# A change to a kernel

A Trainium2 kernel in Tile. Each change is traced through the code before it is run; then its result is given, and at the end why.

## The inputs

From the reference program:

~~~python
D_MODEL = 1024
BATCH = 1
SEQ = 256
DEPTH = 2
N_MIXERS = 2
N_Q_HEADS = 8
N_KV_HEADS = 2
HEAD_DIM = D_MODEL // N_Q_HEADS
Q_PER_KV = N_Q_HEADS // N_KV_HEADS
ROT_DIM = HEAD_DIM // 4
ROPE_THETA = 500000.0
WINDOW = 128
BLOCK = 128
D_RNN = 3 * D_MODEL // 2
N_RNN_BLOCKS = 16
RNN_BLOCK_W = D_RNN // N_RNN_BLOCKS
CONV_W = 4
CONV_LEFT = 2
LRU_C = 8.0
D_FF = 4 * D_MODEL
DN_ALPHA = (2.0 * DEPTH) ** 0.25
DN_BETA = (8.0 * DEPTH) ** -0.25
LN_EPS = 1e-5
ADA_INIT = 0.5
N_ATTN_LAYERS = (DEPTH + N_MIXERS - 1) // N_MIXERS
N_RNN_LAYERS = DEPTH // N_MIXERS
DEPTH_2 = 1
GRID_W = 64
CTX_LEN = 256
D_HY = D_MODEL // 4
D_HG = D_MODEL // 2
D_FN = D_MODEL // 4
D_MIX = D_HY + D_HG + D_FN
HY_ORDER = 2
HY_SHORT_CONV = 3
HY_BANDS = 16
HY_EMB_DIM = 1 + 2 * HY_BANDS
HY_FILTER_HIDDEN = 64
HY_DECAY_TARGET = 1e-2
HY_FAST_DECAY_PCT = 0.3
HY_SLOW_DECAY_PCT = 1.5
D_HY_PROJ = (HY_ORDER + 1) * D_HY
HG_HEAD_DIM = 128
HG_HEADS = D_HG // HG_HEAD_DIM
HG_CHUNK = 64
FN_GROUPS = 4
def setup_inputs(seed=0):
    out = dict(first_inputs(seed))
    for name, value in second_inputs(seed + 1).items():
        if name != "x":
            out[name + "_2"] = value
    return out
def setup_inputs(seed=0):
    import zlib
    import numpy as np
    out = dict(_drawn_inputs(seed))
    spreads = {}
    factors = {'attn_sinks': 8.0,
     'rnn_conv_b': 3.234,
     'rnn_b_a': 31.35,
     'rnn_b_x': 27.615,
     'ctx_2': 25.58,
     'c_ctx_2': 8.0,
     'hy_conv_b_2': 4.297,
     'hy_filt_b1_2': 2.976,
     'hy_filt_b2_2': 2.761,
     'hy_bias_2': 2.977,
     'hg_norm_g_2': 2.816,
     'fn_b_2': 8.0,
     'fn_norm_g_2': 2.697,
     'hy_filt_freq_2': 2.799,
     'hy_norm_g_2': 4.267}
    for name, (base, spread) in spreads.items():
        noise = np.random.default_rng([zlib.crc32(name.encode()), seed]).standard_normal(out[name].shape)
        drawn = base * np.exp(spread * noise) if base else spread * noise
        out[name] = __import__('jax').numpy.asarray(drawn.astype(out[name].dtype))
    for name, factor in factors.items():
        out[name] = (out[name] * factor).astype(out[name].dtype)
    return out
~~~

## The kernel

This version passes the check below. Parts that the changes do not touch are left out, as marked.

~~~python
import math
from contextlib import ExitStack
import numpy as np
import concourse.bass as bass
import concourse.tile as tile
from concourse import mybir
from concourse._compat import with_exitstack
F32 = mybir.dt.float32
F32R = mybir.dt.float32r
I32 = mybir.dt.int32
AF = mybir.ActivationFunctionType
OP = mybir.AluOpType
AX = mybir.AxisListType
PSUM = bass.MemoryType.PSUM
D = 1024
# ... lines 16 to 24 left out
def _consts():
# ... lines 26 to 80 left out
    fl = np.concatenate([np.cos(tl), np.sin(tl)], 1)
    c["c_fl"] = np.ascontiguousarray(fl.reshape(2, 128, 512).transpose(1, 0, 2), dtype=f)
# ... lines 83 to 93 left out
    c["c_hyz"] = np.ascontiguousarray(z.T)
    d = np.linspace(math.log(1e-2) / 1.5, math.log(1e-2) / 0.3, 256, dtype=f)
    dec = np.exp(-tt * np.abs(d)[None, :]).astype(f)
    c["c_dec"] = np.ascontiguousarray(dec.reshape(2, 128, 256).transpose(1, 0, 2))
# ... lines 98 to 105 left out
class Stream:
    def __init__(self, tc, stage, parts, depth, ahead):
        self.tc, self.nc, self.stage, self.parts = tc, tc.nc, stage, parts
        self.depth, self.ahead = depth, ahead
# ... lines 110 to 115 stand in the diff
        self.items.append((tag, ap, False, fn))
    def load_to(self, n):
        while self.loaded < min(n, len(self.items)):
            i = self.loaded
            tag, ap, split, fn = self.items[i]
            t = self.stage.tile([128, 2048], F32, name="stg")
            dst = t[:, :int(np.prod(ap.shape[1:]))]
            if len(ap.shape) == 3:
                dst = dst.rearrange("p (a b) -> p a b", a=ap.shape[1])
            elif len(ap.shape) == 4:
                dst = dst.rearrange("p (a b c) -> p a b c", a=ap.shape[1], b=ap.shape[2])
            self.nc.sync.dma_start(dst, ap)
            self.t[i] = t
            self.loaded += 1
    def split_to(self, n):
        nc = self.nc
        while self.split < min(n, len(self.items)):
            i = self.split
            if self.items[i][2]:
                t = self.t.pop(i)
                parts = []
                with ExitStack() as es:
                    for ins in self.hold:
                        es.enter_context(self.tc.issue_after(ins))
                    self.hold = []
                    size = int(np.prod(self.items[i][1].shape[1:]))
                    for q in range(2):
                        sl = slice(1024 * q, min(1024 * q + 1024, size))
                        w = sl.stop - sl.start
                        h = self.parts.tile([128, 1024], F32R, name="wh")[:, :w]
                        l = self.parts.tile([128, 1024], F32R, name="wl")[:, :w]
                        nc.scalar.activation(h, t[:, sl], AF.Copy)
                        nc.vector.tensor_sub(l, t[:, sl], h.bitcast(F32))
                        parts.append((h, l))
                sh = self.items[i][1].shape
                self.hl[i] = Block(parts, sh[1], 2048 // sh[1])
            self.split += 1
    def step(self, ahead=None):
        ahead = self.ahead if ahead is None else ahead
        i = self.pos
        self.load_to(i + self.depth)
        k, n = i + 1, 0
        while k < len(self.items) and n < ahead and k < i + self.depth:
            n += self.items[k][2]
            k += 1
        self.split_to(k)
# ... lines 162 to 168 stand in the diff
        while True:
            got = self.step(ahead)
            if got is not None:
                assert got[0] == tag, (got[0], tag)
                return got[1]
    def split_ahead(self):
        k = self.pos
        while k < len(self.items) and not self.items[k][2]:
# ... lines 177 to 179 left out
    def drain(self):
        while self.pos < len(self.items) and self.items[self.pos][3] is not None:
            self.step()
@with_exitstack
def tile_model(ctx: ExitStack, tc: tile.TileContext, A, out, dbg=None):
    nc = tc.nc
    PE, V, SC, GP = nc.tensor, nc.vector, nc.scalar, nc.gpsimd
    cst = ctx.enter_context(tc.tile_pool(name="cst", bufs=1))
    stage = ctx.enter_context(tc.tile_pool(name="stage", bufs=NSTAGE))
    parts = ctx.enter_context(tc.tile_pool(name="parts", bufs=NPART))
    res = ctx.enter_context(tc.tile_pool(name="res", bufs=3))
    sml = ctx.enter_context(tc.tile_pool(name="sml", bufs=2))
    def dump(name, ap):
        if dbg and name in dbg:
            dst = dbg[name]
            nc.sync.dma_start(dst, ap)
    W = Stream(tc, stage, parts, NSTAGE, 1)
# ... lines 197 to 226 left out
    csil = cst.tile([128, 3, 8], F32, name="csil")
    for i, (dst, col) in enumerate(((cS, 0), (cS2, 0), (cS2, 1))):
        silu_col(csil[:, i], craw[:, i])
        V.tensor_copy(dst[:, :, col], csil[:, i])
    def newton_rsqrt(y, v, iters=3):
        n = v.shape[1]
        t = sml.tile([128, 8], F32, name="nwt")
        ti = sml.tile([128, 8], I32, name="nwi")
        V.tensor_scalar(ti[:, :n], v.bitcast(I32), 1, None, op0=OP.logical_shift_right)
        V.tensor_scalar(y.bitcast(I32), ti[:, :n], -1.0, float(0x5F3759DF), op0=OP.mult, op1=OP.add)
        for _ in range(iters):
# ... lines 238 to 240 left out
    def rsqrt_col(y, v, eps):
        t = sml.tile([128, 4], F32, name="rqt")
        ti = sml.tile([128, 1], I32, name="rqi")
# ... lines 244 to 247 left out
        for _ in range(3):
            V.scalar_tensor_tensor(t[:, 2:3], y, t[:, 1:2], y, op0=OP.mult, op1=OP.mult)
            V.scalar_tensor_tensor(y, t[:, 2:3], 1.5, y, op0=OP.add, op1=OP.mult)
    def mm3(o, a, b, first, last):
        (ah, al), (bh, bl) = a, b
        PE.matmul(o, ah, bh, start=first, stop=False)
        PE.matmul(o, ah, bl, start=False, stop=False)
        PE.matmul(o, al, bh, start=False, stop=last)
    pes = ExitStack()
    psA = pes.enter_context(tc.tile_pool(name="psA", bufs=4, space=PSUM))
    psB = pes.enter_context(tc.tile_pool(name="psB", bufs=3, space=PSUM))
    psC = pes.enter_context(tc.tile_pool(name="psC", bufs=1, space=PSUM))
    def accb():
        return psA.tile([128, 512], F32, name="acc")
    def gen():
        return psB.tile([128, 512], F32, name="gen")
# ... lines 264 to 269 stand in the diff
        def step(kc, last):
            def fn(t):
                if kc == 0:
                    st["ps"] = psC.tile([128, 512], F32, name="adaps")
                tv = t.rearrange("p (k g n) -> p k g n", k=nk, g=4)
                for j in range(nk):
                    k = kc * nk + j
                    for g in range(4):
# ... lines 278 to 286 stand in the diff
            W.fill(key, ap, step(kc, kc == 8 // nk - 1))
    ADP = {}
    def ada_fill_v(key, col, wv, c0, n, fin):
        st = {}
        nk = 512 // n
        def step(kc, last):
            def fn(t):
                if kc == 0:
                    st["acc"] = ADP["pool"].tile([128, 4 * n], F32, name="adav")
                acc = st["acc"]
                tv = t.rearrange("p (k m) -> p k m", k=nk)
                for j in range(nk):
                    k = kc * nk + j
                    if k == 0:
                        V.tensor_scalar(acc, tv[:, j, :], col[:, k:k + 1], None, op0=OP.mult)
# ... lines 302 to 308 stand in the diff
            W.fill(key, ap, step(kc, kc == 8 // nk - 1))
    def sum_cols(acc, n):
        ps = gen()
        pv = ps[:, 0:8 * n].rearrange("p (k s) -> p k s", k=8)
        for s in range(n):
            for k in range(8):
                PE.matmul(pv[:, k, s:s + 1], acc[:, 1024 * s + k:1024 * s + 1024:8], one, start=True, stop=True)
# ... lines 316 to 322 stand in the diff
            PE.matmul(ps, one.to_broadcast([128, 128]), acc[:, sl], start=True, stop=True)
            V.scalar_tensor_tensor(dst[:, sl], ps, float(add), dst[:, sl], op0=OP.add, op1=OP.add)
        return dst
    def to_cols(R, row):
        ps = gen()
        pv = ps[:, 0:16].rearrange("p (k s) -> p k s", k=8)
        for r in range(2):
            for k in range(8):
                PE.matmul(pv[64 * r:64 * r + 64, k, :], R[:, k::8], ident[:, 32 * r + row::64], start=True, stop=True)
        return pv
    def row_of(g):
# ... lines 334 to 340 stand in the diff
            for q in range(per):
                PE.matmul(ps[:, q * n:(q + 1) * n], row_of(groups[j * per + q]), R[:, :n],
                          start=True, stop=True)
            sl = slice(512 * j, 512 * j + 512)
            V.scalar_tensor_tensor(dst[:, sl], ps, float(add), dst[:, sl], op0=OP.add, op1=OP.add)
        return dst
    def ln_rows(pool, i, j):
        g = pool.tile([128, D], F32, name="lng", bufs=1)
        b = pool.tile([128, D], F32, name="lnb", bufs=1)
        for t, n in ((g, "ln_g"), (b, "ln_b")):
            v = A[n][i, j]
            GP.dma_start(t, bass.AP(tensor=v.tensor, offset=v.offset, ap=[[0, 128], [1, D]]))
        return g, b
    gbc = cst.tile([128, 3, 2, 8], F32, name="gbc")
    for n, (i, j) in enumerate(((0, 0), (0, 1), (1, 0))):
        GP.dma_start(gbc[:, n, 0, :], A["ln_g"][i, j].rearrange("(p k) -> p k", k=8))
        GP.dma_start(gbc[:, n, 1, :], A["ln_b"][i, j].rearrange("(p k) -> p k", k=8))
    adb = cst.tile([128, 4, 2, 8], F32, name="adb")
    for n in range(4):
        b = A["ada_b"][n // 2, n % 2]
        GP.dma_start(adb[:, n], b[0:2048].rearrange("(s p k) -> p s k", s=2, k=8))
    adb2 = cst.tile([128, 4, 8], F32, name="adb2")
    for n, o in enumerate((0, 1024, 3072, 4096)):
        GP.dma_start(adb2[:, n], A["ada_b_2"][0, o:o + 1024].rearrange("(p k) -> p k", k=8))
    MOD = {}
    def ada1(i, j):
        wv = A["ada_w"][i, j].rearrange("(p k) n -> p k n", k=8)
        bv = A["ada_b"][i, j]
        idx = 2 * i + j
        def fin_ss(R, v=False):
# ... lines 371 to 391 left out
    ADA1 = {(i, j): ada1(i, j) for i in range(2) for j in range(2)}
    ss2 = cst.tile([128, 6, 8], F32, name="ss2")
    def ada2(third):
        wv = A["ada_w_2"][0].rearrange("(p k) n -> p k n", k=8)
        bv = A["ada_b_2"][0]
        def fin(R):
            for row in range(2):
                pv = to_cols(R, row)
                V.tensor_add(ss2[:, 2 * row], pv[:, :, 0], adb2[:, 0])
                V.scalar_tensor_tensor(ss2[:, 2 * row + 1], pv[:, :, 1], 1.0, adb2[:, 1], op0=OP.add, op1=OP.add)
                V.tensor_mul(ss2[:, 2 * row + 1], ss2[:, 2 * row + 1], nr[:, 0])
        def fin_v(acc):
            if third == 1:
                MOD["g2"] = gate_sums(acc[:, 0:1024], 0.0, bv[2048:3072])
                pv = sum_cols(acc[:, 1024:2048], 1)
                V.tensor_add(ss2[:, 4], pv[:, :, 0], adb2[:, 2])
            else:
                MOD["g5"] = gate_sums(acc[:, 1024:2048], 0.0, bv[5120:6144])
                pv = sum_cols(acc[:, 0:1024], 1)
                V.scalar_tensor_tensor(ss2[:, 5], pv[:, :, 0], 1.0, adb2[:, 3], op0=OP.add, op1=OP.add)
                V.tensor_mul(ss2[:, 5], ss2[:, 5], nr[:, 1])
        if third:
            return lambda: ada_fill_v("ada", csil[:, 1], wv, 2048 * third, 512, fin_v)
        return lambda: ada_fill("ada", cS2, wv, 0, 512, fin)
# ... lines 416 to 420 left out
    def collect(jobs):
        keep, W.items = W.items, []
        for j in jobs:
            j()
        got, W.items = W.items, keep
        return got
    def spread(n_main, emit, fl):
        done = 0
        for i in range(n_main):
            emit(i)
            want = len(fl) * (i + 1) // n_main
# ... lines 432 to 456 stand in the diff
        W.add("attn_out", wo[:, 2 * m:2 * m + 2, :])
    def mlp_items(i, fl):
        w1, w2 = kview("mlp_w1", i), rview("mlp_w2", i)
        order = []
        for b in range(17):
            if b < 16:
                order.append(("w1", w1[:, :, 256 * b:256 * b + 256]))
# ... lines 464 to 470 stand in the diff
    def rnn_items(fl):
        wi = kview("rnn_w_in", 0).rearrange("p k (two m n) -> p k two m n", two=2, n=128)
        wo_ = rview("rnn_w_out", 0)
        order = []
        for g in range(5):
            if g < 4:
                for m in range(3 * g, 3 * g + 3):
                    order.append(("rnn_in", wi[:, :, :, m, :]))
            if g:
                for m in range(3 * g - 3, 3 * g):
# ... lines 481 to 487 stand in the diff
    def cols(tag, c0, n):
        if tag in ("i", "g"):
            for h in range(2):
                W.add(tag, w2v[:, 4 * h:4 * h + 4, c0:c0 + 512])
# ... lines 492 to 498 left out
    cols("hy", 0, 768)
# ... lines 500 to 554 left out
    def turn_split(pool, src, Asc, Bsc, hH, hL, c0, n=4):
        sv = src.rearrange("p (q k) -> p k q", k=8)
        for q in range(2):
            ps = gen()
            pv = ps.rearrange("p (k n) -> p k n", k=4)
            for k in range(4):
                PE.transpose(pv[:, k, :], sv[:, 4 * q + k, :], ident)
# ... lines 562 to 570 stand in the diff
        return act.tile([128, 8, 256], F32R, name="hH"), act.tile([128, 8, 256], F32R, name="hL")
    def residual(pool, yps, G, xo, xn):
        for t in range(2):
            r = pool.tile([128, D], F32, name="rr", bufs=2)
            st = sml.tile([128, 2, 6], F32, name="bst")
            mv = sml.tile([128, 2], F32, name="bmv")
            for h in range(2):
                sl = slice(512 * h, 512 * h + 512)
                V.tensor_mul(r[:, sl], yps[t][h], G[:, sl])
                V.scalar_tensor_tensor(r[:, sl], xo[:, t, sl], ALPHA, r[:, sl], op0=OP.mult, op1=OP.add)
                V.bn_stats(st[:, h, :], r[:, sl])
            V.bn_aggr(mv, st)
            rs = sml.tile([128, 4], F32, name="rstd")
# ... lines 584 to 586 left out
            SC.activation(xn[:, t, :], r, AF.Identity, bias=rs[:, 2:3], scale=rs[:, 0:1])
    late = []
    def run_late(ins):
        with tc.issue_after(ins.ins):
            while late:
                late.pop(0)()
# ... lines 593 to 596 left out
    def mm_rows(y, hH, hL, w, i, m, first, last):
        wh, wl = w(i)
        for t in range(2):
            ts = slice(128 * t, 128 * t + 128)
            for h in range(2):
                hs = slice(512 * h, 512 * h + 512)
# ... lines 603 to 608 left out
    def rms_of(src, dst):
        n = src.shape[1]
        w = min(n, 512)
        st = sml.tile([128, 2, 6], F32, name="bst")
        mv = sml.tile([128, 4], F32, name="bmv2")
# ... lines 614 to 616 left out
        with tc.high_priority():
            V.scalar_tensor_tensor(mv[:, 2:3], mv[:, 0:1], mv[:, 0:1], mv[:, 1:2], op0=OP.mult, op1=OP.add)
            rsqrt_col(dst, mv[:, 2:3], 1e-6)
    def bc_row(pool, name, ap, n):
        t = pool.tile([128, n], F32, name=name)
        GP.dma_start(t, bass.AP(tensor=ap.tensor, offset=ap.offset, ap=[[0, 128], [1, n]]))
        return t
    sks = ExitStack()
    sxs = ExitStack()
    sxp = sxs.enter_context(tc.tile_pool(name="sx", bufs=1, side="right", reuse_waits="tile"))
    skp = sks.enter_context(tc.tile_pool(name="sk", bufs=1, side="right", reuse_waits="tile"))
# ... lines 628 to 631 left out
    hps = ExitStack()
    HY = {}
    def hy_filters():
        hp = hps.enter_context(tc.tile_pool(name="hyf", bufs=1, side="right", reuse_waits="tile"))
        z = hp.tile([33, 256], F32, name="hyz")
        w1 = hp.tile([33, 64], F32, name="hw1")
        w2 = hp.tile([64, 64], F32, name="hw2")
        w3 = hp.tile([64, 1024], F32, name="hw3")
# ... lines 640 to 651 stand in the diff
        for i, w in enumerate((w1, w2)):
            yield
            ps = gen()
            PE.matmul(ps[:64, :256], w, cur, start=True, stop=True)
# ... lines 656 to 662 left out
            V.tensor_scalar(a, a, 3.1415925, -3.1415925, op0=OP.min, op1=OP.max)
            SC.activation(a, a, AF.Sin)
            cur = a
        yield
# ... lines 667 to 672 stand in the diff
                             dec[:, t:t + 1, :].to_broadcast([128, 2, 256]))
        for o in range(2):
            V.memset(h[0:1, 0, 2 * o + 1, :], 0.0)
        sm = hp.tile([128, 2, 2, 256], F32, name="hsm")
# ... lines 677 to 679 left out
        HY.update(fwd=fwd, sm=sm, df=h)
    def hy_dft():
        def src(s, t):
            return HY["df"][:, t, 0::2, :] if s else HY["sm"][:, t]
        fwd = HY["fwd"]
        for kc in range(2):
            if kc:
                yield
            for s in range(2):
                ps = gen()
                pv = ps.rearrange("p (o c) -> p o c", o=2)
                for t in range(2):
                    o = 256 * s + 128 * kc
                    PE.matmul(ps, fwd[:, t, o:o + 128], src(s, t), start=(t == 0), stop=(t == 1))
                if s == 0:
                    SC.activation(Kre[:, kc], pv, AF.Copy)
                    if kc == 0:
                        SC.activation(Krz, pv, AF.Copy)
                else:
                    SC.activation(Kim[:, kc], pv, AF.Copy)
        V.memset(Kim[0:1, 0], 0.0)
        yield
        ps = gen()
        for t in range(2):
            PE.matmul(ps[:1, :], fwd[:, t, 256:257], src(0, t), start=(t == 0), stop=(t == 1))
# ... lines 705 to 708 left out
    def attention():
        aes = ExitStack()
        ap = aes.enter_context(tc.tile_pool(name="attn", bufs=1, reuse_waits="tile"))
        sk = ap.tile([128, 8], F32, name="sk")
# ... lines 713 to 719 stand in the diff
        ies = ExitStack()
        ip = ies.enter_context(tc.tile_pool(name="ain", bufs=1, reuse_waits="tile"))
        xT = ip.tile([128, 8, 256], F32, name="xT")
        badd = ip.tile([128, 2, 8], F32, name="badd")
# ... lines 724 to 738 left out
        def modulate(c):
            R = ADA0.pop(c)
            ps = gen()
            for s in range(2):
                PE.matmul(ps[:, s:s + 1], R[:, 128 * s:128 * s + 128], one, start=True, stop=True)
            ab = sml.tile([128, 2], F32, name="ab0")
            V.tensor_add(ab, ps[:, 0:2], badd[:, :, c])
            v = ip.tile([128, 256], F32, name="v0", bufs=2)
            SC.activation(v, xT[:, c, :], AF.Identity, bias=ab[:, 0:1], scale=ab[:, 1:2])
            V.tensor_copy(hH[:, c, :], v)
            V.tensor_sub(hL[:, c, :], v, hH[:, c, :].bitcast(F32))
        def project(hy):
            W.step()
# ... lines 752 to 778 stand in the diff
            tm = aw.tile([128, 4, 4, 16], F32, name="rtm")
            cb = cosT[:, t:t + 1, :].to_broadcast([128, nh, 16])
            sb = sinT[:, t:t + 1, :].to_broadcast([128, nh, 16])
            V.tensor_mul(tm[:, 0, :nh], t1, cb)
# ... lines 783 to 787 left out
        def q_rows(ps):
            qn = []
            for t in range(2):
                q = aw.tile([128, 4, 128], F32, name="qn", bufs=4)
                SC.activation(q, ps[t].rearrange("p (h d) -> p h d", h=4), AF.Copy)
                rope(q, t, 4)
                qn.append(q)
            return qn
        def q_turn(qn):
            qT = aw.tile([128, 4, 256], F32, name="qT")
            for t in range(2):
                pt = gen()
                for h in range(4):
                    PE.transpose(pt[:, 128 * h:128 * h + 128], qn[t][:, h, :], ident)
                SC.activation(qT[:, :, 128 * t:128 * t + 128], pt.rearrange("p (h n) -> p h n", h=4), AF.Copy)
            return qT
        def scores(g, qT, t):
            sc = aw.tile([128, 4, 256], F32, name="sc")
            mx = aw.tile([128, 4, 4], F32, name="mx")
            for hp in range(2):
# ... lines 808 to 811 left out
                sl = slice(2 * hp, 2 * hp + 2)
                V.tensor_tensor(sc[:, sl, :], pv, amask[:, t:t + 1, :].to_broadcast([128, 2, 256]), OP.add)
                V.tensor_reduce(mx[:, 0, sl], sc[:, sl, :], axis=AX.X, op=OP.max)
# ... lines 815 to 819 left out
            for h in range(4):
                SC.activation(sc[:, h, :], sc[:, h, :], AF.Exp, bias=mx[:, 0, h:h + 1], scale=QSCALE,
# ... lines 822 to 828 left out
        def p_turn(sc, PT, t):
            for kt in range(2):
# ... lines 831 to 833 left out
                SC.activation(PT[:, kt, :, 128 * t:128 * t + 128], pt.rearrange("p (h n) -> p h n", h=4), AF.Copy)
        def ov(g, PT):
            for hp in range(2):
# ... lines 837 to 839 left out
                    for kt in range(2):
                        PE.matmul(pv[:, h, :], vN[:, kt, 128 * g:128 * g + 128], PT[:, kt, 2 * hp + h, :],
                                  start=(kt == 0), stop=(kt == 1))
# ... lines 843 to 852 stand in the diff
            return aw.tile([128, 2, 4, 256], F32, name="PT", bufs=1)
        hy = hy_filters()
# ... lines 855 to 860 stand in the diff
            SC.activation(k[:, 0:2, :], ps[t][:, 0:256].rearrange("p (h d) -> p h d", h=2), AF.Copy)
# ... lines 862 to 871 stand in the diff
                PE.transpose(pt[:, 128 * h:128 * h + 128], kn[t][:, h, :], ident)
            SC.activation(kT[:, :, 128 * t:128 * t + 128], pt[:, 0:256].rearrange("p (h n) -> p h n", h=2), AF.Copy)
        qT = [q_turn(qn[0])]
# ... lines 875 to 913 stand in the diff
    with tc.manual_schedule(engines={mybir.EngineType.PE}):
        y = attention()
    lnp = aes_act.enter_context(tc.tile_pool(name="lnp", bufs=1, reuse_waits="tile"))
    W.drain()
    W.split_ahead()
    def mlp(i, hH, hL, extra=None):
        mes = ExitStack()
        mp = mes.enter_context(tc.tile_pool(name="mlp", bufs=2, reuse_waits="tile"))
        ADP["pool"] = mes.enter_context(tc.tile_pool(name="adv", bufs=1, reuse_waits="tile"))
        y = [[accb(), accb()], [accb(), accb()]]
        hid = {}
        def up(b):
            w = W.next("w1")
            ps = gen()
            pv = ps.rearrange("p (m n) -> p m n", m=2)
            for m in range(2):
                for k in range(8):
                    mm3(pv[:, m, :], [u[:, 128 * m:128 * m + 128] for u in w(k)],
                        (hH[:, k, :], hL[:, k, :]), k == 0, k == 7)
            r = mp.tile([128, 512], F32, name="mr")
            H = mp.tile([128, 2, 256], F32R, name="mH")
            L = mp.tile([128, 2, 256], F32R, name="mL")
            SC.activation(r, ps, AF.Relu)
            ins = V.tensor_mul(r, r, r)
            Hf, Lf = H.rearrange("p m n -> p (m n)"), L.rearrange("p m n -> p (m n)")
            SC.activation(Hf, r, AF.Copy)
            V.tensor_sub(Lf, r, Hf.bitcast(F32))
            hid[b] = (H, L)
            return ins
        def down(bs):
# ... lines 944 to 955 stand in the diff
            ins = up(b)
            if b == 2:
                run_late(ins)
            if b == 8 and extra is not None:
# ... lines 960 to 964 left out
        W.drain()
        W.split_ahead()
        return y
    def post(y, i, j, nxt):
        with tc.tile_pool(name="post", bufs=1, reuse_waits="tile") as pp:
            residual(pp, y, MOD[i, j, "g"], x_nat, x_nat)
            hT = new_hT()
            ab = MOD[nxt]
# ... lines 973 to 978 stand in the diff
    hH, hL = post(y, 0, 0, (0, 1))
    lbt = cst.tile([128, 3, 8], F32, name="lbt")
    sp = cst.tile([128, 6, 24], F32, name="sp")
# ... lines 982 to 1012 left out
    for key, c0, c1 in (((0, 0), 0, 128), ((1, 0), 96, 128), ((1, 1), 0, 128), ((0, 1), 0, 64), ((2, 1), 64, 128),
                        ((2, 2), 0, 128), ((1, 2), 0, 32)):
# ... lines 1015 to 1017 left out
    bdp = bds.enter_context(tc.tile_pool(name="bd", bufs=1, reuse_waits="tile"))
# ... lines 1019 to 1024 left out
    def load_bd(g):
        for q, n in enumerate(("rnn_w_a", "rnn_w_x")):
            src = A[n][0].rearrange("d n i j -> i n d j")
            def put(key, p0, p1, c0, c1, b, i0, j0):
                o, k0, _ = SLOT[key]
# ... lines 1030 to 1044 left out
    hH, hL = post(y, 0, 1, (1, 0))
    def recurrent(hH, hL):
        es = ExitStack()
        rp = es.enter_context(tc.tile_pool(name="rnn", bufs=1, reuse_waits="tile"))
        rw = es.enter_context(tc.tile_pool(name="rnnw", bufs=2, reuse_waits="tile"))
# ... lines 1050 to 1056 left out
        def gin(g):
            xr[g] = rw.tile([128, 3, 256], F32, name="xr")
            ge[g] = rw.tile([128, 3, 256], F32, name="ge")
            for j in range(3):
# ... lines 1061 to 1081 left out
                ins = V.scalar_tensor_tensor(ge[g][:, j], s, 1.0, gg, op0=OP.add, op1=OP.mult)
            return ins
        def gates(g):
            hs = []
            for d in range(2):
# ... lines 1087 to 1089 left out
                for mt in range(3):
# ... lines 1091 to 1099 left out
                    SC.activation(ti[:, mt], pv[:, 1, :], AF.Tanh, bias=hb[:, 1, c:c + 1], scale=0.5)
                    SC.activation(aa[:, mt], tr[:, mt], AF.Exp, bias=sn4[:, c:c + 1], scale=sn4[:, c:c + 1])
                    SC.activation(tr[:, mt], tr[:, mt], AF.Tanh, bias=sp4[:, c:c + 1], scale=sp4[:, c:c + 1])
# ... lines 1103 to 1106 left out
                hs.append((aa, ti, tr))
            if g < 2:
                load_bd(g + 2)
            for d in range(2):
                h = hs[d][2]
                SC.activation(h, h, AF.Sqrt)
            for d in range(2):
                aa, ti, h = hs[d]
# ... lines 1115 to 1121 left out
            sq = [h for _, _, h in hs]
            a, b = sq
            V.tensor_add(a, a, b)
            V.scalar_tensor_tensor(a, a, 0.25, ge[g], op0=OP.mult, op1=OP.mult)
            H = rw.tile([128, 3, 256], F32R, name="yH", bufs=1)
            L = rw.tile([128, 3, 256], F32R, name="yL", bufs=1)
            SC.activation(H, a, AF.Copy)
# ... lines 1129 to 1155 stand in the diff
        return y
    y = recurrent(hH, hL)
    hH, hL = post(y, 1, 0, (1, 1))
    bds.close()
    ces = ExitStack()
    cp = ces.enter_context(tc.tile_pool(name="ctx", bufs=1, side="right", reuse_waits="tile"))
# ... lines 1162 to 1165 left out
    bp = cp.tile([128, 2, D], F32, name="bp")
    def forget(dst, d, hd):
        c = 4 * d + hd
        V.tensor_scalar(dst, dst, lbt[:, 1, c:c + 1], lbt[:, 0, c:c + 1], op0=OP.mult, op1=OP.add)
    def context_inputs():
        with tc.tile_pool(name="ctxi", bufs=1, side="right", reuse_waits="tile") as pj:
            for t in range(2):
                src = pj.tile([128, D], F32, name="xin")
                GP.dma_start(src, A["ctx_2"][0, 128 * t:128 * t + 128, :])
                rs = sml.tile([128, 1], F32, name="rs1")
                rms_of(src, rs)
                SC.activation(src, src, AF.Identity, scale=rs)
                turn_split(pj, src, ss2[:, 3], ss2[:, 2], H3, L3, 128 * t, 2)
        g, b = ln_rows(lnp, 1, 1)
        for t in range(2):
            GP.dma_start(bp[:, t], A["c_pos"][128 * t:128 * t + 128, :])
            V.tensor_add(bp[:, t], bp[:, t], b)
        return g
    def context_proj():
        wi = [W.next("i"), W.next("i", 0)]
        for t in range(2):
            ps = gen()
            ts = slice(128 * t, 128 * t + 128)
# ... lines 1189 to 1229 left out
    with tc.tile_pool(name="post", bufs=1, reuse_waits="tile") as pp:
# ... lines 1231 to 1242 left out
        return psa_.tile([128, 512], F32, name="acc")
# ... lines 1244 to 1249 left out
        for _ in main:
# ... lines 1251 to 1254 left out
    mq = mxs.enter_context(tc.tile_pool(name="mixo", bufs=1, reuse_waits="tile"))
# ... lines 1256 to 1258 left out
    with tc.tile_pool(name="x2p", bufs=2, reuse_waits="tile") as xp:
# ... lines 1260 to 1269 left out
    mp_ = mxs.enter_context(tc.tile_pool(name="mixt", bufs=1, reuse_waits="tile"))
# ... lines 1271 to 1273 left out
    def to_mix(pool, src, t, m0, cols):
        n = src.shape[1] // 128
        ps = gen()
        pv = ps.rearrange("p (m n) -> p m n", m=4)
# ... lines 1278 to 1282 left out
        sl = (slice(None), slice(m0, m0 + n), slice(128 * t, 128 * t + 128))
# ... lines 1284 to 1286 left out
    wp = m5.enter_context(tc.tile_pool(name="mixa", bufs=1, side="right", reuse_waits="tile"))
    fwd = wp.tile([128, 2, 512], F32, name="fwd")
# ... lines 1289 to 1298 left out
    fl = wp.tile([128, 2, 512], F32, name="fl")
# ... lines 1300 to 1364 left out
        AT = res.tile([128, D], F32, name="gate").rearrange("p (j n) -> p j n", j=2)
# ... lines 1366 to 1445 left out
    wp = m6.enter_context(tc.tile_pool(name="hgrn", bufs=1, side="right", reuse_waits="tile"))
# ... lines 1447 to 1451 left out
    def out_rows(w, i, m, t, first, last):
        wh, wl = w(i)
        ts = slice(128 * t, 128 * t + 128)
        for h in range(2):
            hs = slice(512 * h, 512 * h + 512)
            mm3(y[t][h], (MH[:, m, ts], ML[:, m, ts]), (wh[:, hs], wl[:, hs]), first, last)
    def values():
        for tag in ("i", "g"):
            wi = [W.next(tag), W.next(tag, 0)]
            for t in range(2):
                ps = gen()
                ts = slice(128 * t, 128 * t + 128)
# ... lines 1464 to 1482 left out
    def hgrn(p):
# ... lines 1484 to 1548 left out
        for t in range(2):
            ps = gen()
            for j in range(2):
                hd = 2 * p + j
                sl = slice(128 * hd, 128 * hd + 128)
                ts = slice(256 * j + 128 * t, 256 * j + 128 * t + 128)
# ... lines 1555 to 1579 left out
    ws = [W.next("out2"), W.next("out2", 0)]
# ... lines 1581 to 1584 left out
    with tc.tile_pool(name="x5p", bufs=2, reuse_waits="tile") as xp:
        for t in range(2):
            for h in range(2):
                sl = slice(512 * h, 512 * h + 512)
# ... lines 1589 to 1595 left out
    xp = mo.enter_context(tc.tile_pool(name="moe", bufs=1, reuse_waits="tile"))
# ... lines 1597 to 1605 left out
    Asc, Bsc = ss2[:, 5], ss2[:, 4]
    with tc.tile_pool(name="rtr", bufs=1, reuse_waits="tile") as rp:
        hv = rp.tile([128, 8, 256], F32, name="hv")
        for t in range(2):
# ... lines 1610 to 1614 left out
            for q in range(2):
# ... lines 1616 to 1619 left out
                for k in range(4):
                    kk = 4 * q + k
                    SC.activation(hv[:, kk, 128 * t:128 * t + 128], pv[:, k, :], AF.Identity,
                                  bias=Bsc[:, kk:kk + 1], scale=Asc[:, kk:kk + 1])
# ... lines 1624 to 1668 left out
        V.tensor_scalar(gr, gr, 0.5, None, op0=OP.is_lt)
        V.tensor_scalar(er, er, 1.5, None, op0=OP.is_lt)
# ... lines 1671 to 1691 left out
    gw = gws.enter_context(tc.tile_pool(name="moew", bufs=2, reuse_waits="tile"))
    def moe_pass(base, W):
        mes = ExitStack()
        pA = mes.enter_context(tc.tile_pool(name="mA", bufs=4, space=PSUM))
        pG = mes.enter_context(tc.tile_pool(name="mG", bufs=2, space=PSUM))
        pM = mes.enter_context(tc.tile_pool(name="mM", bufs=2, space=PSUM))
        acc = [[pA.tile([128, 512], F32, name="macc") for _ in range(2)] for _ in range(2)]
# ... lines 1699 to 1703 left out
        G, HG, HID, Y = {}, {}, {}, {}
        def mi():
            return pM.tile([128, 512], F32, name="mmi")
        def gather(p):
# ... lines 1708 to 1717 left out
            for q in range(4):
# ... lines 1719 to 1721 left out
                for k in range(2):
# ... lines 1723 to 1727 left out
                    SC.activation(v[:, k, :], pv[:, k, :], AF.Identity,
                                  bias=Bsc[:, kk:kk + 1], scale=Asc[:, kk:kk + 1])
# ... lines 1730 to 1733 left out
        def up(e):
            gH, gL = HG[e // 2]
            sl = slice(128 * (e % 2), 128 * (e % 2) + 128)
# ... lines 1737 to 1745 left out
            hid = gw.tile([128, 512], F32, name="mhid")
# ... lines 1747 to 1749 left out
        def turn(e):
            hid = HID.pop(e)
# ... lines 1752 to 1755 left out
            hH = gw.tile([128, 4, 128], F32R, name="mhH")
# ... lines 1757 to 1762 left out
            ws = sml.tile([128, 1], F32, name="mws")
# ... lines 1764 to 1768 left out
        def down(e):
            hH, hL, ws, st = HID.pop(e)
# ... lines 1771 to 1773 left out
            for h in range(2):
                ps = mi()
                hs = slice(512 * h, 512 * h + 512)
# ... lines 1777 to 1800 left out
        for t in range(2):
            for h in range(2):
                sl = slice(512 * h, 512 * h + 512)
# ... lines 1804 to 1815 left out
    ow = mo.enter_context(tc.tile_pool(name="ow", bufs=2, reuse_waits="tile"))
# ... lines 1817 to 1847 left out
~~~

## The check

Each version is built for the chip and then run in the instruction-level simulator with its race detector on. The run must end, and the outputs must be finite and agree with the reference within bounds. A version can fail by a data race, a semaphore race, a deadlock, NaN or inf, wrong values, a read of memory that it has not written, or a refusal by the build. The simulator fills memory that was never written with NaN and refuses most reads of bytes that still belong to an earlier tile. Tile gives a tile its slot at its first write; tiles of one tag take their slots in the order in which the code first writes them, while other ready work may be reordered; a deadlock over slots is found when the kernel is built. The race detector takes semaphore waits and drains, with what follows from them, as order. Queue order serves between TensorE's matmuls and transposes, except in the row-tile case below; on another engine it does not order a compute instruction's write after an earlier compute instruction's read, whatever the distance. It also counts as data races, when nothing orders them, two engines on one PSUM bank and 32-partition quadrant, reads included; two matmuls from different row tiles of one tiling mode into one bank and quadrant; and two Pool instructions in which different Q7 cores both read or both write the same 16 partitions, the cores being counted from each operand's start partition. A wait on an engine's compute instruction covers its earlier compute instructions. Most reads of SBUF or PSUM bytes last written under another tensor's name are refused, padding included.

## Change 1, to the kernel above

~~~diff
--- before.py
+++ after.py
@@ -110,6 +110,7 @@
         self.items, self.t, self.hl = [], {}, {}
         self.loaded = self.split = self.pos = 0
         self.hold = []
+        self.holdv = []
     def add(self, tag, ap):
         self.items.append((tag, ap, True, None))
     def fill(self, tag, ap, fn):
@@ -162,7 +163,11 @@
         self.pos += 1
         it = self.items[i]
         if it[3] is not None:
-            it[3](self.t.pop(i))
+            with ExitStack() as es:
+                for ins in self.holdv:
+                    es.enter_context(self.tc.issue_after(ins))
+                self.holdv = []
+                it[3](self.t.pop(i))
             return None
         return it[0], self.hl.pop(i)
     def next(self, tag, ahead=None):
@@ -264,6 +269,13 @@
     nr = cst.tile([128, 2, 8], F32, name="nr")
     GP.dma_start(nr[:, 0], A["norm1_g_2"][0].rearrange("(p k) -> p k", k=8))
     GP.dma_start(nr[:, 1], A["norm2_g_2"][0].rearrange("(p k) -> p k", k=8))
+    FIN = {"keep": False, "jobs": []}
+    def finish(job=None):
+        if job is not None:
+            FIN["jobs"].append(job)
+        if job is None or not FIN["keep"]:
+            while FIN["jobs"]:
+                FIN["jobs"].pop(0)()
     def ada_fill(key, cs, wv, c0, n, fin):
         st = {}
         nk = 512 // n
@@ -278,9 +290,9 @@
                         PE.matmul(st["ps"][32 * g:32 * g + 32, :n], cs[:, k, :], tv[:, j, g, :],
                                   start=(k == 0), stop=(k == 7))
                 if last:
-                    R = sml.tile([128, 512], F32, name="adaR")
+                    R = sml.tile([128, 512], F32, name="adaR", bufs=1)
                     V.tensor_copy(R[:, :n], st["ps"][:, :n])
-                    fin(R)
+                    finish(lambda: fin(R))
             return fn
         for kc in range(8 // nk):
             ap = wv[:, kc, c0:c0 + 2048] if nk == 1 else wv[:, nk * kc:nk * kc + nk, c0:c0 + 4 * n]
@@ -302,7 +314,7 @@
                     else:
                         V.scalar_tensor_tensor(acc, tv[:, j, :], col[:, k:k + 1], acc, op0=OP.mult, op1=OP.add)
                 if last:
-                    fin(acc)
+                    finish(lambda: fin(acc))
             return fn
         for kc in range(8 // nk):
             ap = wv[:, kc, c0:c0 + 2048] if nk == 1 else wv[:, nk * kc:nk * kc + nk, c0:c0 + 4 * n]
@@ -316,7 +328,7 @@
         return pv
     def gate_sums(acc, add, ap):
         dst = res.tile([128, D], F32, name="gate")
-        GP.dma_start(dst, bass.AP(tensor=ap.tensor, offset=ap.offset, ap=[[0, 128], [1, D]]))
+        nc.sync.dma_start(dst, bass.AP(tensor=ap.tensor, offset=ap.offset, ap=[[0, 128], [1, D]]))
         for j in range(2):
             ps = gen()
             sl = slice(512 * j, 512 * j + 512)
@@ -334,7 +346,7 @@
         return ident[:, 32 * g:32 * g + 1].to_broadcast([128, 128])
     def gate_rows(R, n, groups, add, ap):
         dst = res.tile([128, D], F32, name="gate")
-        GP.dma_start(dst, bass.AP(tensor=ap.tensor, offset=ap.offset, ap=[[0, 128], [1, D]]))
+        nc.sync.dma_start(dst, bass.AP(tensor=ap.tensor, offset=ap.offset, ap=[[0, 128], [1, D]]))
         for j in range(len(groups) * n // 512):
             ps = gen()
             per = 512 // n
@@ -432,25 +444,31 @@
             W.items.extend(fl[done:want])
             done = want
     ADA0 = {}
+    VCH = ()
     def ada0(c):
         def fn(t):
             tv = t.rearrange("p (j n) -> p j n", j=8)
+            if c in VCH:
+                R = sml.tile([128, 256], F32, name="adaQ")
+                V.tensor_scalar(R, tv[:, 0, :], csil[:, 0, 0:1], None, op0=OP.mult)
+                for j in range(1, 8):
+                    V.scalar_tensor_tensor(R, tv[:, j, :], csil[:, 0, j:j + 1], R, op0=OP.mult, op1=OP.add)
+                ADA0[c] = R
+                return
             ps = psC.tile([128, 512], F32, name="adaps")
             for j in range(8):
                 g = j % 4
                 PE.matmul(ps[32 * g:32 * g + 32, :256], cS[:, j, :], tv[:, j, :], start=(j < 4), stop=(j >= 4))
-            R = sml.tile([128, 512], F32, name="adaR")
+            R = sml.tile([128, 512], F32, name="adaR", bufs=1)
             V.tensor_copy(R[:, :256], ps[:, :256])
             ADA0[c] = R
         ap = A["ada_w"][0, 0][:, 0:2048].rearrange("(p j) (s c n) -> c p j s n", j=8, s=2, n=128)[c]
         W.fill("ada", ap, fn)
     wv, wo = rview("attn_w_in", 0), rview("attn_w_out", 0)
-    for k in range(-2, 8):
-        if k >= 0:
-            W.add("attn_in", wv[:, k, :])
-        if k + 2 < 8:
-            ada0(k + 2)
-    fl = collect([ADA1[0, 0][1], ADA1[0, 1][0]])
+    for k in range(8):
+        ada0(k)
+        W.add("attn_in", wv[:, k, :])
+    fl = collect([ADA1[0, 1][0], ADA1[0, 0][3]])
     for m in range(4):
         n0, n1 = ((0, 6), (6, 8), (8, 10), (10, 12))[m]
         W.items.extend(fl[n0:n1])
@@ -464,7 +482,7 @@
             if b:
                 order.append(("w2", w2[:, 2 * b - 2:2 * b, :]))
         spread(len(order), lambda k: W.add(*order[k]), fl)
-    fl = collect([ADA1[0, 1][3], *ADA1[1, 0][2:], *ADA1[1, 1][2:]])
+    fl = collect([ADA1[0, 1][3], *ADA1[1, 0][2:], ADA1[1, 1][3]])
     mlp_items(0, fl)
     rest = collect([ada2(0)])
     W.items.extend(rest[:4])
@@ -481,7 +499,7 @@
                     if m % 2 == 0:
                         order.append(("rnn_out", wo_[:, m:m + 2, :]))
         spread(len(order), lambda k: W.add(*order[k]), fl)
-    rnn_items([])
+    rnn_items(collect([ADA1[1, 1][0]]))
     W.items.extend(rest[4:])
     mlp_items(1, collect([ada2(1), ada2(2)]))
     w2v = kview("w_in_2", 0)
@@ -562,9 +580,12 @@
             sl = (slice(None), slice(4 * q, 4 * q + 4), slice(c0, c0 + 128))
             v = pool.tile([128, 4, 128], F32, name="tv", bufs=n)
             for k in range(4):
-                SC.activation(v[:, k, :], pv[:, k, :], AF.Identity,
-                              bias=Bsc[:, 4 * q + k:4 * q + k + 1], scale=Asc[:, 4 * q + k:4 * q + k + 1])
-            V.tensor_copy(hH[sl], v)
+                a, b = Asc[:, 4 * q + k:4 * q + k + 1], Bsc[:, 4 * q + k:4 * q + k + 1]
+                if k % 2:
+                    V.tensor_scalar(v[:, k, :], pv[:, k, :], a, b, op0=OP.mult, op1=OP.add)
+                else:
+                    SC.activation(v[:, k, :], pv[:, k, :], AF.Identity, bias=b, scale=a)
+            SC.activation(hH[sl], v, AF.Copy)
             last = V.tensor_sub(hL[sl], v, hH[sl].bitcast(F32))
         return last.ins
     def new_hT():
@@ -640,12 +661,12 @@
         dec = hp.tile([128, 2, 256], F32, name="dec")
         col = hp.tile([64, 4], F32, name="hcol")
         fwd = hp.tile([128, 2, 512], F32, name="fwdf")
-        GP.dma_start(z, A["c_hyz"])
-        GP.dma_start(w1, A["hy_filt_w1_2"][0])
-        GP.dma_start(w2, A["hy_filt_w2_2"][0])
-        GP.dma_start(w3, A["hy_filt_w3_2"][0])
-        GP.dma_start(dec, A["c_dec"])
-        GP.dma_start(fwd, A["c_fwd"])
+        nc.sync.dma_start(z, A["c_hyz"])
+        nc.sync.dma_start(w1, A["hy_filt_w1_2"][0])
+        nc.sync.dma_start(w2, A["hy_filt_w2_2"][0])
+        nc.sync.dma_start(w3, A["hy_filt_w3_2"][0])
+        nc.sync.dma_start(dec, A["c_dec"])
+        nc.sync.dma_start(fwd, A["c_fwd"])
         for i, n in enumerate(("hy_filt_b1_2", "hy_filt_b2_2", "hy_filt_freq_2")):
             GP.dma_start(col[:, i:i + 1], A[n][0].rearrange("(p o) -> p o", o=1))
         cur = z
@@ -667,6 +688,8 @@
         h = hp.tile([128, 2, 4, 256], F32, name="hh")
         for t in range(2):
             for q in range(2):
+                if t or q:
+                    yield
                 ps = gen()
                 PE.matmul(ps, cur[:, 128 * t:128 * t + 128], w3[:, 512 * q:512 * q + 512], start=True, stop=True)
                 V.tensor_mul(h[:, t, 2 * q:2 * q + 2, :], ps.rearrange("p (a c) -> p a c", a=2),
@@ -713,7 +736,7 @@
         v = A["attn_sinks"][0]
         GP.dma_start(sk, bass.AP(tensor=v.tensor, offset=v.offset, ap=[[0, 128], [1, 8]]))
         amask = ap.tile([128, 2, 256], F32, name="amask")
-        GP.dma_start(amask, A["c_amask"])
+        nc.sync.dma_start(amask, A["c_amask"])
         kT = ap.tile([128, 2, 256], F32, name="kT")
         vN = ap.tile([128, 2, 256], F32, name="vN")
         hH, hL = new_hT()
@@ -752,27 +775,31 @@
             turn_in()
             kv = [gen(), gen()]
             modulate(0)
-            W.step()
-            modulate(1)
             qa = [[accb(), accb()], [accb(), accb()]]
             for c in range(8):
                 w = W.next("attn_in")
-                if c < 6:
-                    W.step()
                 (qh, ql), (kh, kl) = w.parts
                 def rows(ps, t, wh, wl):
                     ts = slice(128 * t, 128 * t + 128)
                     mm3(ps, (hH[:, c, ts], hL[:, c, ts]), (wh, wl), c == 0, c == 7)
+                if 0 < c < 7:
+                    W.step()
                 for t in range(2):
                     rows(kv[t], t, kh, kl)
+                if c == 0:
+                    W.step()
+                if c < 7:
+                    modulate(c + 1)
                 for g in range(2):
                     sl = slice(512 * g, 512 * g + 512)
                     for t in range(2):
                         rows(qa[g][t], t, qh[:, sl], ql[:, sl])
-                    if g == 0 and c < 6:
-                        modulate(c + 2)
-                if c in (1, 4, 6):
-                    next(hy, None)
+                if c == 1:
+                    next(hy)
+                if c in (3, 5, 6):
+                    next(hy)
+                if c == 6:
+                    next(hy)
             return kv, qa
         def rope(x, t, nh):
             t1, t2 = x[:, :, 0:16], x[:, :, 16:32]
@@ -843,10 +870,10 @@
                 sl = slice(4 * g + 2 * hp, 4 * g + 2 * hp + 2)
                 SC.activation(oH[:, sl, :], pv, AF.Copy)
                 V.tensor_sub(oL[:, sl, :], pv, oH[:, sl, :].bitcast(F32))
-        def rows_of(w, m, t):
+        def rows_of(w, m, t, hh=(0, 1)):
             wh, wl = w(m % 2)
             ts = slice(128 * t, 128 * t + 128)
-            for h in range(2):
+            for h in hh:
                 hs = slice(512 * h, 512 * h + 512)
                 mm3(y[t][h], (oH[:, m, ts], oL[:, m, ts]), (wh[:, hs], wl[:, hs]), m == 0, m == 7)
         def new_PT():
@@ -855,6 +882,7 @@
         ps, qa = project(hy)
         ies.close()
         aw = aes.enter_context(tc.tile_pool(name="attw", bufs=2, reuse_waits="tile"))
+        ADP["pool"] = aes.enter_context(tc.tile_pool(name="adv", bufs=1, reuse_waits="tile"))
         kn = []
         for t in range(2):
             k = aw.tile([128, 4, 128], F32, name="qn", bufs=4)
@@ -862,10 +890,11 @@
             SC.activation(vN[:, t, :], ps[t][:, 256:512], AF.Copy)
             rope(k[:, 0:2, :], t, 2)
             kn.append(k)
+        next(hy)
+        qn = [q_rows(qa[0])]
         next(hy, None)
-        qn = [q_rows(qa[0])]
+        FIN["keep"] = True
         dft = hy_dft()
-        next(dft)
         for t in range(2):
             pt = gen()
             for h in range(2):
@@ -875,39 +904,49 @@
         qn.append(q_rows(qa[1]))
         W.step()
         S00 = scores(0, qT[0], 0)
+        W.step()
         S01 = scores(0, qT[0], 1)
-        next(dft)
         W.step()
         qT.append(q_turn(qn[1]))
         W.step()
-        W.step()
+        next(dft)
         PT = new_PT()
         p_turn(S00, PT, 0)
         S10 = scores(1, qT[1], 0)
+        W.step()
+        W.step()
         p_turn(S01, PT, 1)
         oH, oL = new_hT()
         y = [[accb(), accb()], [accb(), accb()]]
         ws = [W.next("attn_out")]
-        next(dft, None)
         ov(0, PT)
         S11 = scores(1, qT[1], 1)
-        ws.append(W.next("attn_out"))
         for m in range(2):
             for t in range(2):
                 rows_of(ws[0], m, t)
+        W.drain()
+        ws.append(W.next("attn_out"))
         PT = new_PT()
         p_turn(S10, PT, 0)
         for t in range(2):
             rows_of(ws[1], 2, t)
+        finish()
+        W.drain()
         ws.append(W.next("attn_out"))
         p_turn(S11, PT, 1)
         for t in range(2):
             rows_of(ws[1], 3, t)
+        W.drain()
         ws.append(W.next("attn_out", 0))
+        FIN["keep"] = False
+        finish()
         ov(1, PT)
         for t in range(2):
-            for m in range(4, 8):
-                rows_of(ws[m // 2], m, t)
+            for h in range(2):
+                for m in range(4, 8):
+                    rows_of(ws[m // 2], m, t, (h,))
+        for _ in dft:
+            pass
         aes.close()
         return y
     channel_loads()
@@ -944,12 +983,12 @@
             ws = [W.next("w2", 0 if b == 15 else None) for b in bs]
             for t in range(2):
                 ts = slice(128 * t, 128 * t + 128)
-                for b, w in zip(bs, ws):
-                    H, L = hid[b]
-                    for k in range(2):
-                        wh, wl = w(k)
-                        for h in range(2):
-                            hs = slice(512 * h, 512 * h + 512)
+                for h in range(2):
+                    hs = slice(512 * h, 512 * h + 512)
+                    for b, w in zip(bs, ws):
+                        H, L = hid[b]
+                        for k in range(2):
+                            wh, wl = w(k)
                             mm3(y[t][h], (H[:, k, ts], L[:, k, ts]), (wh[:, hs], wl[:, hs]),
                                 b == 0 and k == 0, b == 15 and k == 1)
         for b in range(16):
@@ -973,6 +1012,7 @@
             for t in range(2):
                 ins = turn_split(pp, x_nat[:, t, :], ab[:, 0], ab[:, 1], hT[0], hT[1], 128 * t)
         W.hold = [ins]
+        W.holdv = [ins]
         g, b = ln_rows(lnp, i, j)
         late.append(lambda: affine(x_nat, g, b))
         return hT
@@ -1129,27 +1169,26 @@
             V.tensor_sub(L, a, H.bitcast(F32))
             yT[g] = (H, L)
         cur = {}
-        def gout(g, ts_):
+        def gout(g):
             H, L = yT[g]
             for m in range(3 * g, 3 * g + 3):
-                if m % 2 == 0 and ts_[0] == 0:
+                if m % 2 == 0:
                     cur[m // 2] = W.next("rnn_out", 0 if m == 10 else None)
+            order = [(m, t, h) for m in range(3 * g, 3 * g + 3) for t in range(2) for h in range(2)]
+            if g == 3:
+                order.sort(key=lambda o: o[1:])
+            for m, t, h in order:
                 wh, wl = cur[m // 2](m % 2)
-                for t in ts_:
-                    ts = slice(128 * t, 128 * t + 128)
-                    for h in range(2):
-                        hs = slice(512 * h, 512 * h + 512)
-                        mm3(y[t][h], (H[:, m - 3 * g, ts], L[:, m - 3 * g, ts]), (wh[:, hs], wl[:, hs]),
-                            m == 0, m == 11)
+                ts, hs = slice(128 * t, 128 * t + 128), slice(512 * h, 512 * h + 512)
+                mm3(y[t][h], (H[:, m - 3 * g, ts], L[:, m - 3 * g, ts]), (wh[:, hs], wl[:, hs]), m == 0, m == 11)
         for g in range(4):
             ins = gin(g)
             if g == 1:
                 run_late(ins)
             gates(g)
             if g:
-                gout(g - 1, (0, 1))
-        for t in range(2):
-            gout(3, (t,))
+                gout(g - 1)
+        gout(3)
         es.close()
         W.drain()
         W.split_ahead()
~~~

### Trace

1. The diff hunk by hunk.
   - `Stream` gains `holdv`. A fill callback now runs under `issue_after` for those instructions.
   - `FIN`/`finish` can defer the closing job of a fill.
   - Tag `adaR` in `sml` goes to one slot. `ada_fill` and `ada_fill_v` call `finish`.
   - `gate_sums` and `gate_rows` load on the sync queue, as do the filter constants and `amask`.
   - `ada0` gets a dead branch (`VCH = ()`). The stream order becomes ada0(k), attn_in k.
   - Fill lists move: `ADA1[0, 0][3]` replaces `[0, 0][1]`, `ADA1[1, 1][3]` replaces `[1, 1][2:]`, and `rnn_items` receives `ADA1[1, 1][0]`.
   - `turn_split` shares its affine between VectorE and ScalarE, and the hH copy goes to ScalarE.
   - `hy_filters` gets three more yields. `project` and `attention` are reordered, with a new `adv` pool.
   - The loops of `rows_of`, `down` and `gout` are reordered. `post` sets `W.holdv`.

2. Does the projection consume the stream in order? The leading `W.step()` takes ada0(0) and `modulate(0)` pops it. At c=0, `W.next` takes attn_in 0, `W.step()` takes ada0(1), and `modulate(1)` follows. At c=3 the order is attn_in 3, ada0(4), `modulate(4)`. At c=6 it is attn_in 6, ada0(7), `modulate(7)`, and c=7 takes only attn_in 7. All 16 items are used, and each `hH[:, c]` is written before `rows` reads it. With one `adaR` slot, the readers of R(c) precede the write of R(c+1), so `ADA0.pop(c)` settles that tag here.

3. Do the generators run out early? The printed yields of `hy_filters` number three plus three. `next(hy)` is called at c=1, 3, 5, 6 and 6, then once after `kn`: six calls, six yields. `next(hy, None)` then reaches `HY.update`. `hy_dft` has two yields; one `next(dft)` and the final `for _ in dft` finish it. HY is filled before the first `next(dft)`.

4. Which fills are PE fills? In the old attention, nothing had set `ADP["pool"]` before `ADA1[0, 0][1]` and `ADA1[0, 1][0]` ran, and `ada_fill_v` indexes that key. Entries 0 and 1 are therefore `ada_fill` forms using psC. All four `ADA1` entries come from one `ada1`, so `ADA1[1, 1][0]` is also an `ada_fill`. The old split ended at 12 items, which fits eight shift-and-scale items (n=512, nk=1) plus four gate items (n=256, nk=2). The body at lines 371 to 391 is left out.

5. Attention's new list is eight PE items, then four VectorE items. Six `W.step()` calls take items 0 to 5, then attn_out 0 comes. `W.drain()` takes 6 and 7, where item 7 writes R and defers its job. `finish()` runs that job. The next two drains take 8, 9 and 10, 11, and `acc` lies in `adv`, opened earlier. `FIN["keep"] = False; finish()` reads acc before `aes.close()`. No second `adaR` is opened while one is pending, so no stall arises here.

6. Does the `ada_fill` chain keep its bank alone elsewhere? `psC` has `bufs=1`, and the tag `adaps` serves every `ada_fill`. The stream after the first MLP is `rest[:4]`, `rnn_items(...)`, `rest[4:]`. `rest` is `ada2(0)`, hence `ada_fill("ada", cS2, wv, 0, 512, fin)`, with nk=1 and eight items.
   - The `W.drain()` ending `mlp(0, ...)` reaches `rest[0]`; kc is 0, so `st["ps"] = psC.tile(...)` takes the one slot at its first matmul. Items 1 to 3 accumulate there.
   - Its last access is `V.tensor_copy(R[:, :n], st["ps"][:, :n])`, at kc=7, the last item of `rest[4:]`.
   - Previously `rnn_items([])` put no fill between. Now eight fills of `ADA1[1, 1][0]` stand there. The first has its own `st`, kc=0, and asks psC for another `adaps`.

7. Can the second tile get its slot? Its first matmul waits for the release of `ada2`'s tile, which waits for `rest[7]`. Those matmuls are later in code, yet PE's manual schedule covers only `attention()`, so other ready work may go first. The question becomes whether `rest[4:]` can become ready.
   - Each needs a `stg` tile from `stage`, `bufs=NSTAGE`, first written in code order.
   - The `spread` runs over 18 main items (12 `rnn_in`, 6 `rnn_out`) and places the eight fills by `8 * (i + 1) // 18`: the first after i=2, a middle one (the fifth) after i=11, the last after i=17.
   - Each of the eight stage tiles is read only by matmuls blocked on psC, so none is released. After NSTAGE such tiles no further weight can be loaded: `rnn_out` blocks, and `rest[4:]` are never loaded.
   - Only at least nine slots of 8 KiB (72 KiB per partition) would let a `rest` tile pass behind them. NSTAGE stands in the left-out lines; with fewer than nine the cycle closes: psC slot, `rest[7]`, its stage slot, the blocked fills, psC slot. `issue_after` opens no way out.

8. The remaining places. In `turn_split`, VectorE reads PSUM with pointer scalars from SBUF and writes SBUF, which is legal, and the two engines' accesses to one bank are ordered by Tile's bank tracking. `hH[sl]` is now written by ScalarE as F32R, a form that `split_to` already uses. The sync loads with zero partition step repeat only a source, which the Trainium skill's DMA page allows.

9. `gout` with g=3 sorts by (t, h). It loads `cur[5]` at m=10; m=9 uses `cur[4]`, loaded at m=8 in g=2. The start at m==0 and the stop at m==11 stay first and last for each bank. In `down`, the first b with k=0 still comes first for each (t, h). The sums stay right.

10. Weighing: the attention reorder, generator counts and reordered sums close. The one fault is two open `adaps` chains on a single-slot pool, the earlier finishing only after the later in the weight stream. The stage pool, filled in order, makes it a cycle unless NSTAGE is unusually large. The forecast is a slot deadlock found at the build.

Verdict before the run: it deadlocks (chance of passing: 8 in 100).

### Result

The version deadlocked.

~~~text
DeadlockException: Deadlock detected!
Tile adaps_3662 (needed by I-3663, InstMatmult from kernel.py::290) is waiting for a slot of tag 'adaps' (without tag= or offset=, a tile's tag is its name) of pool 'psC' (bufs=1); all of that tag's slots are held by adaps_3188.
Tile gate_6843 (needed by I-6844, InstDMACopy from kernel.py::331) is waiting for a slot of tag 'gate' (without tag= or offset=, a tile's tag is its name) of pool 'res' (bufs=3); all of that tag's slots are held by gate_2883, gate_3170, gate_6030.
Tile lng_6019 (needed by I-6021, InstDMACopy from kernel.py::364) is waiting for a slot of tag 'lng' (without tag= or offset=, a tile's tag is its name) of pool 'lnp' (bufs=1); all of that tag's slots are held by lng_5042.
Tile lnb_6020 (needed by I-6022, InstDMACopy from kernel.py::364) is waiting for a slot of tag 'lnb' (without tag= or offset=, a tile's tag is its name) of pool 'lnp' (bufs=1); all of that tag's slots are held by lnb_5043.
Tile stg_4139 (needed by I-4140, InstDMACopy from kernel.py::128) is waiting for a slot of tag 'stg' (without tag= or offset=, a tile's tag is its name) of pool 'stage' (bufs=5); all of that tag's slots are held by stg_3205, stg_3479, stg_3738, stg_3998, stg_4133.
If the tiles on a line above must be live at the same time, raise bufs= for their tag or give some of them another tag.
  line 1883, in kernel: with tile.TileContext(nc) as tc:
~~~

## Trying a fix

Steps 6 and 7 found this fault: adaps_3188 is the tile of rest[0], adaps_3662 the first ADA1[1, 1][0] tile asking the bufs=1 pool psC. All five stg slots are held, below the nine of step 7. The ada2(0) chain must finish before the other opens.

~~~diff
--- before.py
+++ after.py
@@ -486,5 +486,5 @@
     mlp_items(0, fl)
     rest = collect([ada2(0)])
-    W.items.extend(rest[:4])
+    W.items.extend(rest)
     def rnn_items(fl):
         wi = kview("rnn_w_in", 0).rearrange("p k (two m n) -> p k two m n", two=2, n=128)
@@ -501,5 +501,4 @@
         spread(len(order), lambda k: W.add(*order[k]), fl)
     rnn_items(collect([ADA1[1, 1][0]]))
-    W.items.extend(rest[4:])
     mlp_items(1, collect([ada2(1), ada2(2)]))
     w2v = kview("w_in_2", 0)
~~~

The drain after mlp(0) now runs all eight ada2(0) fills, so adaps and adaR are released before the recurrent fills start, and those end before post asks for MOD[1, 1]. No buffer is added. The waiting gate, lng and lnb tiles look like consequences. The risk is a second fault hidden in the reordered attention, the stricter VectorE order of holdv, or left-out lines; a pass is more likely than not. Chance of passing: 80 in 100.

The patched version passed the check.

The run confirms that the build ends and the outputs agree; the patched version was not run on a chip. The patch cures the fault and keeps every line of change 1; it gives up the late place of `rest[4:]`, now drained before the recurrent block. "must finish before the other opens" is too strict: either chain may go first. Matching `adaps_3188` and `adaps_3662` to `rest[0]` and `ADA1[1, 1][0]` rests partly on the left-out body of `ada1`.

## Why change 1 failed

Tile decides the case: a slot stays held until its tile is released, and tiles of one tag are first written in code order. Here the first chain gives `adaps` back only after `rest[7]` has copied it into `adaR`, and that copy comes later in the code than the copy of the `ADA1[1, 1][0]` chain into a tile of the same tag. The earlier copy waits for the blocked chain, so the cycle closes through `adaR` as well as through `stage`. Letting the two chains follow one another in the stream breaks this cycle. The older kernel also held a half-done `ada2(0)` chain across the recurrent block, but `rnn_items([])` put no other user of `psC` there.

On a chip. The build stops while the instructions are being ordered, so no program exists and nothing reaches a chip.

The trace in hindsight. The forecast of the trace was right: step 6 found the two open chains, and step 7 found the cycle through the stage slots. The message gives `stage` as `bufs=5`, so that cycle does close. Steps 7 and 10 are wrong to offer a large NSTAGE as a way out. With nine slots `rest[4:]` could be loaded, but the copy of `rest[7]` into `adaR` would still wait for the first write of the earlier `adaR` tile, which belongs to the blocked chain. Step 4 had to infer the kinds of the `ADA1` entries, because their body is left out; the wait for `adaps` agrees with it but does not name `ADA1[1, 1][0]`. The attention, `turn_split`, `down` and `gout` edits remain in the patched version, which passed, so they hid no second fault that the check finds.

To carry over. When accumulation chains are moved in one ordered weight stream, check that no chain opens while another that shares its single-slot PSUM tag still has items later in the stream, If one does, look at what its remaining items need: stage slots held by the blocked items, and tags such as `adaR` that both chains write, whose tiles are first written in code order.
